# A change to a kernel

A Trainium2 kernel in raw Bass. Each change is traced through the code before it is run; then its result is given, and at the end why.

## The inputs

From the reference program:

~~~python
D_MODEL = 1024
BATCH = 1
SEQ = 512
DEPTH = 1
D_MIX = D_MODEL
D_REC = D_MIX // 2
D_ATT = D_MIX - D_REC
N_LRU_BLOCKS = 8
LRU_BLOCK = D_REC // N_LRU_BLOCKS
LRU_C = 8.0
CONV_WIDTH = 4
HEAD_DIM = 64
N_HEADS = D_ATT // HEAD_DIM
DILATED_PATTERNS = ((128, 1), (512, 4), (2048, 16))
ROPE_THETA = 10000.0
NORM_EPS = 1e-6
NEG_INF = -1e30
D_IN_PROJ = 2 * D_REC + 4 * D_ATT
SPLIT_IDX = (D_REC, 2 * D_REC, 2 * D_REC + D_ATT, 2 * D_REC + 2 * D_ATT, 2 * D_REC + 3 * D_ATT)
DEPTH_2 = 2
GRID_W = 64
CTX_LEN = 256
Q_BLOCK = 128
EPS = 1e-6
N_MOD = 6
A_HEADS = D_MODEL // 256
A_VDIM = 2 * HEAD_DIM
B_HEADS = D_MODEL // 128
B_KV_HEADS = B_HEADS // 4
B_GROUP = B_HEADS // B_KV_HEADS
A_Q = A_HEADS * 2 * HEAD_DIM
A_K = A_HEADS * 2 * HEAD_DIM
A_V = A_HEADS * A_VDIM
B_Q = B_HEADS * HEAD_DIM
B_K = B_KV_HEADS * HEAD_DIM
B_V = B_KV_HEADS * HEAD_DIM
EVEN_SPLITS = [A_Q, A_Q + A_K, A_Q + A_K + A_V, A_Q + A_K + A_V + B_Q, A_Q + A_K + A_V + B_Q + B_K]
MLA_NOPE = 64
def setup_inputs(seed=0):
    out = dict(first_inputs(seed))
    for name, value in second_inputs(seed + 1).items():
        if name != "x":
            out[name + "_2"] = value
    return out
def setup_inputs(seed=0):
    import zlib
    import numpy as np
    out = dict(_drawn_inputs(seed))
    spreads = {}
    factors = {'conv_b': 4.05,
     'b_rg_a': 8.0,
     'b_rg_x': 8.0,
     'b_ada_2': 4.578,
     'norm_mix_2': 3.808,
     'a_qk_norm_2': 6.244,
     'diff_lambda_2': 4.528,
     'a_subln_2': 2.972,
     'b_qk_norm_2': 8.0,
     'mla_q_norm_2': 8.0,
     'mla_kv_norm_2': 5.1,
     'mla_qk_norm_2': 8.0}
    for name, (base, spread) in spreads.items():
        noise = np.random.default_rng([zlib.crc32(name.encode()), seed]).standard_normal(out[name].shape)
        drawn = base * np.exp(spread * noise) if base else spread * noise
        out[name] = __import__('jax').numpy.asarray(drawn.astype(out[name].dtype))
    for name, factor in factors.items():
        out[name] = (out[name] * factor).astype(out[name].dtype)
    return out
~~~

## The kernel

This version passes the check below. Parts that the changes do not touch are left out, as marked.

~~~python
from contextlib import ExitStack
import numpy as np
import concourse.bass as bass
from concourse import mybir
ALU = mybir.AluOpType
ACT = mybir.ActivationFunctionType
F32 = mybir.dt.float32
FR = mybir.dt.float32r
I32 = mybir.dt.int32
U32 = mybir.dt.uint32
AX = mybir.AxisListType.X
D = 1024
NT = 512
NC = 256
NA = NT + NC
# ... lines 16 to 33 left out
def perm(k):
    return slice(512 * (k // 4) + k % 4, 512 * (k // 4) + 512, 4)
def constants():
    ident = np.eye(128, dtype=np.float32)
# ... lines 38 to 57 left out
    return {"k_ident": ident, "k_mask": mask.astype(np.float32), "k_sel": sel.reshape(128, 384), "k_inv": inv,
            "k_grid": grid(64), "k_gridm": grid(32)}
class Counts:
    def __init__(self, nc, ctx, known):
        self.nc, self.ctx, self.known = nc, ctx, known
        self.sems, self.n, self.found, self.bank = {}, {}, {}, {}
    def sem(self, name):
        if name not in self.sems:
            self.sems[name] = self.ctx.enter_context(self.nc.semaphore("s_" + name))
        return self.sems[name]
    def up(self, name, *key, by=1):
        n = self.n[name] = self.n.get(name, 0) + by
        self.found[(name, *key)] = n
        return self.sem(name), by
# ... lines 72 to 77 left out
class Engine:
    def __init__(self, name, engine, counts):
        self.name, self.e, self.c, self.seen = name, engine, counts, {}
    def up(self, name, *key, by=1):
        return self.c.up(name, *key, by=by)
# ... lines 83 to 86 left out
    def wait_ge(self, name, *key):
        if name == "read":
            b, v = self.c.bank[key]
            name = f"read{b}"
        elif name == "full":
            name = f"full{self.c.bank[key][0]}"
            v = self.c.value(name, key)
        else:
            v = self.c.value(name, key)
        if self.seen.get(name, 0) < v:
            self.e.wait_ge(self.c.sem(name), v)
            self.seen[name] = v
# ... lines 99 to 107 left out
        self.c.bank[label] = (b, n + 1)
        return b
    def full(self, *label):
        return self.e.up(f"full{self.c.bank[label][0]}", *label)
def program(nc, T, out, known):
    ctx = ExitStack()
    with ctx:
        C = Counts(nc, ctx, known)
        v, s, g, pe, sp = nc.vector, nc.scalar, nc.gpsimd, nc.tensor, nc.sync
        V, S, G, P, Q = (Engine("V", v, C), Engine("S", s, C), Engine("G", g, C), Engine("P", pe, C),
                         Engine("Q", sp, C))
        K = Banks(P, C)
# ... lines 120 to 127 stand in the diff
        RW = [ctx.enter_context(nc.sbuf_tensor(f"RW{i}", [128, 4096], FR)) for i in range(3)] + RWX
        PS = ctx.enter_context(nc.psum_tensor("PS", [128, 8, 512], F32))
        psf = PS[:].rearrange("p b n -> p (b n)")
        def bank(b):
            return PS[:, b, :]
        class Region:
            def __init__(self, kb, size):
                self.at, self.end = int(kb * 256), int((kb + size) * 256)
            def take(self, n, parts=128, dt=F32):
                a = AR[0:parts, self.at:self.at + n]
                self.at += n
                assert self.at <= self.end, (self.at, self.end)
                return a if dt == F32 else a.bitcast(dt)
        X = AR[:, 0:4096].rearrange("p (j d) -> p j d", j=4)
        CX = AR[:, 4096:6144].rearrange("p (j d) -> p j d", j=2)
        XALL = AR[:, 0:6144].rearrange("p (j d) -> p j d", j=6)
        GB = [AR[:, (24 + 4 * i) * 256:(28 + 4 * i) * 256] for i in range(4)]
        MS = Region(40, 4)
        RB0, RB1 = (AR[:, (44 + 4 * i) * 256:(48 + 4 * i) * 256] for i in range(2))
# ... lines 147 to 153 stand in the diff
        stats = MS.take(480)
        sl2 = MS.take(256).rearrange("p (k m) -> p k m", m=32)
        BCOL = MS.take(48).rearrange("p (a k) -> p a k", k=8)
        PCOL = MS.take(48).rearrange("p (k a) -> p k a", a=6)
        st_at = [0]
        def st(n):
            a = stats[:, st_at[0]:st_at[0] + n]
            st_at[0] += n
            assert st_at[0] <= 480
            return a
        ident, sel, mask, inv = M.take(128), M.take(384), M.take(512), M.take(32)
        gq, gm = M.take(256), M.take(192)
        rows = AR[0:NROWS, H0:H0 + 128]
        WAX = AR[:, H0 + 4096:H0 + 5120].rearrange("p (a c n) -> p a c n", a=2, c=4)
        pos_i = AR[0:4, H0 + 5120:H0 + 5248].bitcast(I32)
        pos_f = AR[0:4, H0 + 5248:H0 + 5376]
        dlam = AR[:, H0 + 5376:H0 + 5632]
        COL = M.take(NROWS)
        brows = AR[0:48, H0 + 128:H0 + 256]
        prows = AR[0:6, F0 + 8192:F0 + 9216]
        sl = AR[:, H0 + 5632:H0 + 5888].rearrange("p (k m) -> p k m", m=32)
        MC = {j: M.take(16).rearrange("p (k m) -> p k m", m=2) for j in (0, 1, 3, 4)}
        MG = {1: M.take(16).rearrange("p (k m) -> p k m", m=2), 4: M.take(16).rearrange("p (k m) -> p k m", m=2)}
        cosb, sinb = M.take(128).rearrange("p (j f) -> p j f", j=4), M.take(128).rearrange("p (j f) -> p j f", j=4)
        lamc = M.take(8)
        QP = [[M.take(128) for _ in range(2)] for _ in range(2)]
        wrt = M.take(128).rearrange("p (k e) -> p k e", e=16)
        IDX = M.take(16, 96, U32)
        GT = M.take(16)
        MSC = M.take(104)
        nlam = lamc[:, 5:6]
        def col(name, i=0, n=None):
# ... lines 186 to 192 stand in the diff
            LOADS.append((key, src))
        def cyc(key, src, shape, slots):
            add(key, src, shape, slots[rr[0] % len(slots)])
# ... lines 196 to 202 stand in the diff
                for h in range(2):
                    colchunk(("ada", l, j, h), w, j * 1024 + h * 512, j * 1024 + h * 512 + 512, slots)
# ... lines 205 to 211 stand in the diff
                expert_load("up", l, e)
                if e < 15:
                    expert_load("gate", l, e + 1)
                expert_load("down", l, e)
        ada_loads(-1, [0, 1], two + [2, 3])
        for i in range(6):
            colchunk(("win", i), T["w_in"][0], i * 512, i * 512 + 512, two)
        ada_loads(-1, [2], two)
        ada_loads(0, [0, 1, 2], two)
        for i in range(2):
            colchunk(("wout", i), T["w_out"][0], i * 512, i * 512 + 512, two)
        for i, (a, b) in enumerate(EVEN_CH):
            colchunk(("even", i), T["w_in_even_2"][0], a, b, two)
        for i in range(2):
            colchunk(("oute", i), T["w_out_even_2"][0], i * 512, i * 512 + 512, two)
        ada_loads(0, [3, 4], two)
        ada_loads(0, [5], three)
        ada_loads(1, [0], three)
        expert_loads(0)
        ada_loads(1, [1, 2], three)
        colchunk(("odd",), T["w_in_odd_2"][0], 0, 416, two)
# ... lines 233 to 235 left out
        for i in range(2):
            colchunk(("outo", i), T["w_out_odd_2"][0], i * 512, i * 512 + 512, two)
        ada_loads(1, [3, 4], two)
        ada_loads(1, [5], three)
        expert_loads(1)
        def weight(key):
            slot, _, (k, n) = LOAD_AT[key]
            return SLOT[slot][:, 0:k * n].rearrange("p (c n) -> p c n", c=k)
        def weight_wait(e, key):
            e.wait_ge(f"w{LOAD_AT[key][0]}", key)
        def slot_freed(e, slot, key):
# ... lines 247 to 249 left out
            elif kind == "win":
                e.wait_ge("full", "win", key[1], 3)
            elif kind == "wout":
                e.wait_ge("full", "mixb", 3, 1)
            elif kind == "even":
                e.wait_ge("full", "even", key[1], 3 if key[1] < 2 else 5)
            elif kind == "oute":
                e.wait_ge("full", "oute", key[1], 5)
            elif kind == "outo":
                e.wait_ge("full", "outo", key[1], 3)
            elif kind == "odd":
                e.wait_ge("full", "odd", 5)
            elif kind in ("qup", "kvup"):
                e.wait_ge("full", "pv", "o3", 15)
            elif key[1] == 0:
# ... lines 265 to 303 left out
                e.wait_ge("full", "adab", l, j, ada_groups(l, j)[-1][0], 1)
            else:
                e.wait_ge("full", "adat", l, j)
        def sp_bias(l, j):
            n = BIAS_ROW.index((l, j))
            Mm = 1 if l < 0 else 2
            if n:
                Q.wait_ge("read", "ada", *BIAS_ROW[n - 1], 1)
            else:
                Q.wait_ge("rb0", 0)
# ... lines 314 to 316 left out
            sp.dma_start(RB0[0:Mm, :], src).then_inc(*Q.up("bias", l, j, by=16))
# ... lines 318 to 329 left out
        def pe_ada_end(l, j, b):
# ... lines 331 to 340 left out
            else:
                K.fill(b, "adat", l, j)
                for k in range(8):
                    m = pe.matmul(bank(b)[:, 16 * k:16 * k + Mm],
                                  RB1[:, perm(k) if j > 2 else slice(128 * k, 128 * k + 128)], sel[:, 0:128 * Mm:128], start=True, stop=True)
# ... lines 346 to 431 left out
        def hT_wait(e, tag, c=7):
# ... lines 433 to 436 left out
            elif c:
                e.wait_ge("read", "hT", tag, c - 1, 0)
        def pe_hT(tag, behind=None):
            n = 0
            xn_wait(P, tag)
            for c in range(8):
                for pi, (j0, nj, m_) in enumerate(HTP[tag]):
                    b = K.fill(4 + n % 2, "hT", tag, c, pi)
                    n += 1
                    for j in range(nj):
                        m = pe.transpose(bank(b)[:, 128 * j:128 * j + 128],
                                         XN6[:, j0 + j, perm(c) if tag in ("m0", "m1") else
                                             slice(128 * c, 128 * c + 128)], ident)
# ... lines 450 to 502 left out
        def pool_attn(A):
            for i, u in enumerate(A.units):
                r_ = u["row"]
                if u["cell_before"]:
                    G.wait_ge("full", "sc", *u["cell_before"])
                u["ready"](G)
                G.wait_ge("qz", 0)
                g.tensor_copy(u["cell"][64 * r_:64 * r_ + 64, :], u["q"]).then_inc(*G.up("qp", A.tag, i))
        def pe_attn(A, fill=None):
            n = len(A.units)
            for step in range(n + 4):
# ... lines 514 to 529 left out
                if 0 <= i < n and not A.units[i].get("skip"):
# ... lines 531 to 536 left out
                    for k in range(A.units[i]["nk"] // 128):
                        m = pe.transpose(PS[:, 4 + k // 4, 128 * (k % 4):128 * (k % 4) + 128],
                                         pc[:, 128 * k:128 * k + 128], ident)
# ... lines 540 to 594 left out
        def dve_max(A, i):
            u = A.units[i]
            nk, p0 = u["nk"], 2 * (i % 2)
            nm = A.mx[:, i % 8:i % 8 + 1]
# ... lines 599 to 602 left out
            if A.masked:
                if i >= 4:
                    V.wait_ge("full", "tr", A.tag, i - 4)
                v.tensor_tensor_reduce(out=A.Pb[i % len(A.Pb)][:, 0:nk], in0=sc_, in1=mask[:, u["moff"]:u["moff"] + nk],
                                       scale=1.0, scalar=-3e38, op0=ALU.add, op1=ALU.max, accum_out=nm)\
                    .then_inc(*V.read("sc", A.tag, i))
                V.wait_ge("read", "sc", A.tag, i)
                v.tensor_scalar(nm, nm, -1.0, None, ALU.mult).then_inc(*V.up("mx", A.tag, i))
            else:
                v.tensor_reduce(nm, sc_, AX, ALU.max, negate=True).then_inc(*V.up("mx", A.tag, i))
# ... lines 613 to 620 left out
        def dve_attn(A, fill=None):
            n = len(A.units)
            for step in range(n + 4):
# ... lines 624 to 635 left out
                elif 0 <= i < n:
# ... lines 637 to 663 left out
        OUTP = {"oute": 6, "outo": 4}
        def ot_parts(nts):
            return [(c, j0, nj) for c in range(8) for (j0, nj) in ([(0, 4), (4, 2)] if nts == 6 else [(0, 4)])]
        def pe_outproj(key, O, OT):
            nts = OUTP[key]
            for k, (c, j0, nj) in enumerate(ot_parts(nts)):
                b = K.fill(4 + k % 2, "ot", key, k)
                for j in range(nj):
                    m = pe.transpose(bank(b)[:, 128 * j:128 * j + 128], O[:, j0 + j, 128 * c:128 * c + 128], ident)
# ... lines 673 to 687 left out
        def act_outproj(key, OT, scale_blk):
            for k, (c, j0, nj) in enumerate(ot_parts(OUTP[key])):
# ... lines 690 to 697 left out
        def dve_outproj(key, OT, scale_blk, tmps, l):
            nts = OUTP[key]
# ... lines 700 to 720 left out
        def pool_outproj(key, tmps):
            n = 0
            for h in range(2):
                for j in range(OUTP[key]):
                    dst = XALL[:, j, 512 * h:512 * h + 512]
                    G.wait_ge("read", key, h, j)
                    g.tensor_tensor(dst, dst, tmps[n % 2], ALU.add).then_inc(*G.up("res", key, n))
                    n += 1
        def res_wait(e, key):
            e.wait_ge("res", key, 2 * OUTP[key] - 1)
        def act_loads():
            s.dma_start(ident, T["k_ident"]).then_inc(*S.up("d0", "x", by=16))
            for name, k in ROWS:
# ... lines 734 to 736 left out
                elif len(src.shape) == 2:
# ... lines 738 to 740 left out
                s.dma_start(rows[ROW_AT[name]:ROW_AT[name] + k, :], src).then_inc(*S.up("d0", "x", by=16))
            for j in range(4):
                s.dma_start(X[:, j, :], T["x"][0, 128 * j:128 * j + 128, :]).then_inc(*S.up("d1", "x", by=16))
            s.dma_start(mask, T["k_mask"]).then_inc(*S.up("d1", "x", by=16))
            s.dma_start(inv, T["k_inv"][0].partition_broadcast(128)).then_inc(*S.up("d1", "x", by=16))
            s.dma_start(pos_i, T["positions"].rearrange("a (r q) -> (a r) q", q=128)).then_inc(*S.up("d1", "x", by=16))
            S.wait_ge("wax0", 0)
            for a, nm in enumerate(("w_rg_a", "w_rg_x")):
                for b in range(2):
                    s.dma_start(WAX[64 * b:64 * b + 64, a, :, 64 * b:64 * b + 64],
                                T[nm][0].rearrange("(c b) i j -> b i c j", b=2)[b]).then_inc(*S.up("d1", "x", by=16))
            for i, (nm, r) in enumerate((("a_qk_norm_2", 0), ("a_qk_norm_2", 1), ("b_qk_norm_2", 0),
                                         ("b_qk_norm_2", 1))):
                s.dma_start(gq[:, 64 * i:64 * i + 64], T[nm][0, r].partition_broadcast(128))\
                    .then_inc(*S.up("d1", "x", by=16))
            s.dma_start(gm, T["mla_qk_norm_2"][0].rearrange("a b -> (a b)").partition_broadcast(128))\
                .then_inc(*S.up("d1", "x", by=16))
            s.dma_start(dlam, T["diff_lambda_2"][0].rearrange("a b -> (a b)").partition_broadcast(128))\
                .then_inc(*S.up("d1", "x", by=16))
            for j in range(2):
                s.dma_start(CX[:, j, :], T["ctx_2"][0, 128 * j:128 * j + 128, :]).then_inc(*S.up("d1", "x", by=16))
        sa8, sa16, s16 = st(8), st(16), st(16)
        def sp_loads():
            for l in range(-1, 2):
                b_ = (T["b_ada"] if l < 0 else T["b_ada_2"][l:l + 1])
                sp.dma_start(brows[16 * l + 16:16 * l + 32, :], b_.rearrange("a (r q) -> (a r) q", q=128)[0:16, :])\
                    .then_inc(*Q.up("d2", "x", by=16))
                if l >= 0:
                    sp.dma_start(prows[2 * l:2 * l + 2, :],
                                 b_[:, 3072:5120].rearrange("a (r q) -> (a r) q", q=1024))\
                        .then_inc(*Q.up("d2", "x", by=16))
            sp.dma_start(prows[4:6, :], T["norm_ffn_2"]).then_inc(*Q.up("d2", "x", by=16))
            sp.dma_start(sel, T["k_sel"]).then_inc(*Q.up("d2", "x", by=16))
            sp.dma_start(GB[0], T["norm_post"][0].partition_broadcast(128)).then_inc(*Q.up("d2", "x", by=16))
        def pe_cols():
            P.wait_ge("d0", "x")
            K.fill(7, "col")
            pe.transpose(bank(7)[:, 0:NROWS], rows, ident[0:NROWS, 0:NROWS]).then_inc(*K.full("col"))
        def pe_bcols():
            P.wait_ge("d2", "x")
            K.fill(5, "bcol")
            pe.transpose(bank(5)[:, 0:48], brows, ident[0:48, 0:48]).then_inc(*K.full("bcol"))
            K.fill(4, "pcol")
            for k in range(8):
                m = pe.transpose(bank(4)[:, 6 * k:6 * k + 6], prows[:, perm(k)], ident[0:6, 0:6])
# ... lines 786 to 817 left out
        stg = [AR[:, XN0 + 1024 * i:XN0 + 1024 * i + 1024] for i in range(2)]
        norm_mem("n1")
        pcol = st(4)
        ang, kk, rr_ = (AR[:, XN0 + 2048 + 128 * i:XN0 + 2176 + 128 * i].rearrange("p (j f) -> p j f", j=4)
                        for i in range(3))
        e4, d4, s2_, pl, nba, nbx, sp8, nsp8 = (st(4) for _ in range(8))
        A1, A2, A3, A4, A5 = (AR[:, XN0 + o:XN0 + o + 512] for o in (2560, 3072, 3584, 4096, 4608))
        YT = [A2, A3]
        def pe_pos():
            P.wait_ge("pos", 0)
            K.fill(6, "pos")
            pe.transpose(bank(6)[:, 0:4], pos_f, ident[0:4, 0:4]).then_inc(*K.full("pos"))
# ... lines 830 to 1012 left out
        def pe_qk_turn(n, j):
            b = K.fill(6 + j % 2, "qk", n, j)
            P.wait_ge("rope", n, j)
            for c in range(4):
                m = pe.transpose(bank(b)[:, 128 * c:128 * c + 128], stg[j % 2][:, 128 * c:128 * c + 128], ident)
# ... lines 1018 to 1087 left out
        AT1 = Attn("a1", units, [AR[:, H0 + 512 * i:H0 + 512 * i + 512] for i in range(4)],
                   [AR[:, H0 + 2048 + 512 * i:H0 + 2560 + 512 * i] for i in range(2)], masked=True, fill=fills)
# ... lines 1090 to 1093 left out
        def pe_fill1(it):
            if it == ("lru", 0):
                pe_lru(3)
            if it[0] == "ada":
                _, l, j, h, k = it
# ... lines 1099 to 1160 left out
        def act_yb():
            S.wait_ge("full", "qk", 3, 3)
            for j in range(4):
                S.wait_ge("yb", j)
                s.activation(AR[:, XN0 + 512 * j:XN0 + 512 * j + 512], OO[:, j, :], ACT.Square,
                             accum_out=ssb[:, j:j + 1]).then_inc(*S.up("ybsq", j))
            act_rstd("yb")
        def pe_ybT():
            P.wait_ge("yb", "n", 3)
            for c in range(4):
                b = K.fill(4 + c % 2, "ybT", c)
                for j in range(4):
                    m = pe.transpose(bank(b)[:, 128 * j:128 * j + 128], OO[:, j, 128 * c:128 * c + 128], ident)
# ... lines 1174 to 1194 left out
        def act_wout():
            S.wait_ge("rs", "ya")
            for j in range(4):
                for h in range(2):
# ... lines 1199 to 1202 left out
                    s.activation(AR[:, XN0 + 2048 + 512 * h:XN0 + 2560 + 512 * h], dst, ACT.Square,
# ... lines 1204 to 1228 left out
        TBL = AR[:, XN0 + 4096:XN0 + 6144].rearrange("p (s j c f) -> p s j c f", s=4, j=4, c=2)
        gq4 = gq.rearrange("p (s f) -> p s f", s=4)
        STG = []
        for i in range(2):
            o_ = XN0 + 2048 * i
            STG.append((AR[:, o_:o_ + 512], AR[:, o_ + 512:o_ + 1024], AR[:, o_ + 1024:o_ + 1536],
                        AR[:, o_ + 1536:o_ + 1568]))
        def act_grid():
            S.wait_ge("full", "ybT", 3)
            s.dma_start(grid, T["k_grid"]).then_inc(*S.up("grid", "e", by=16))
# ... lines 1239 to 1282 left out
        def pe_even():
            nb_ = 0
            for kind, *ij in EVEN:
                if kind == "hT":
                    pe_hT("ne")
                elif kind == "mm":
# ... lines 1289 to 1299 left out
                elif kind == "ht":
# ... lines 1301 to 1304 left out
                    for k in range(4 if i < 4 else 2):
                        m = pe.transpose(bank(b)[:, 128 * k:128 * k + 128], U_[:, 128 * k:128 * k + 128], ident)
                    m.then_inc(*K.full("hturn", i, j))
        def act_even():
            S.wait_ge("full", "mixb", 3, 1)
            for kind, *ij in EVEN:
                if kind == "hT":
                    act_hT("ne")
                elif kind == "mm":
# ... lines 1314 to 1321 left out
                elif kind == "hn":
# ... lines 1323 to 1331 left out
                elif kind == "ht":
# ... lines 1333 to 1338 left out
        def dve_even():
            for kind, *ij in EVEN:
                if kind == "hT":
                    dve_hT("ne")
                elif kind == "hn":
# ... lines 1344 to 1384 left out
        Pb4 = [AR[:, H0 + 768 * i:H0 + 768 * i + 768] for i in range(4)]
        PTb = [AR[:, H0 + 3072 + 768 * i:H0 + 3840 + 768 * i] for i in range(2)]
# ... lines 1387 to 1410 left out
        sq = AR[:, H0 + 4608:H0 + 5120]
# ... lines 1412 to 1442 left out
        tmps = [AR[:, H0 + 512 * i:H0 + 512 * i + 512] for i in range(2)]
# ... lines 1444 to 1449 left out
        MLAST = {0: "oute", 1: "outo"}
        XDRAM = {0: T["x_rows"], 1: out.rearrange("a t d -> (a t) d")}
        def piece_list(l):
            return [(key, hf) for key, src in LOADS if key[0] in ("gate", "up", "down") and key[1] == l
                    for hf in range(2)]
        PIECES = {l: piece_list(l) for l in range(2)}
        PIECE_AT = {l: {p: i for i, p in enumerate(PIECES[l])} for l in range(2)}
        lt, tk = AR[0:16, H0 + 768:H0 + 1536], AR[0:48, H0:H0 + 512]
        vals, idxu = AR[0:48, H0 + 512:H0 + 576], AR[0:48, H0 + 576:H0 + 640].bitcast(U32)
        idxf = AR[0:48, H0 + 640:H0 + 704]
        def dims(l):
# ... lines 1461 to 1467 stand in the diff
            aF = RA[:, 0:16 * R + 64]
            XT = AR[:, H0 + 4864:H0 + 4864 + 8 * R].rearrange("p (k c) -> p k c", c=R)
            return xs, yo, ac, xF, aF, XT
        def hi_lo(a, nk, R):
# ... lines 1472 to 1478 stand in the diff
            return w[:, nk * hf:nk * hf + nk, :].rearrange("p k n -> p (k n)")
        def pe_route(l):
            parts = HTP[f"m{l}"]
            P.wait_ge("rt", l)
            for pi in range(len(parts)):
                K.fill(6 + pi, "route", l, pi)
            def route(c):
                hT_wait(P, f"m{l}", c)
                out_ = []
# ... lines 1488 to 1494 left out
        def pe_topk(l):
# ... lines 1496 to 1499 left out
            for j in range(nts):
                m = pe.transpose(bank(6)[:, 16 * j:16 * j + 16], lt[:, 128 * j:128 * j + 128], ident[0:16, 0:16])
# ... lines 1502 to 1505 left out
            for j in range(4):
                m = pe.transpose(bank(7)[0:16, 128 * j:128 * j + 128], aff[:, j, :], ident)
            m.then_inc(*K.full("tk", l, 0))
            if nts == 6:
                K.fill(6, "tk", l, 1)
                for j in range(2):
                    m = pe.transpose(bank(6)[0:16, 128 * j:128 * j + 128], aff[:, 4 + j, :], ident)
                m.then_inc(*K.full("tk", l, 1))
        def pe_idx(l):
            K.fill(7, "ix", l, 0)
            P.wait_ge("topk", l)
            pe.transpose(bank(7)[0:64, 0:16], idxf[0:16, :], ident[0:16, 0:16])
            pe.transpose(bank(7)[0:64, 16:32], vals[0:16, :], ident[0:16, 0:16]).then_inc(*K.full("ix", l, 0))
            if l == 0:
                K.fill(6, "ix", l, 1)
                pe.transpose(bank(6)[0:32, 32:48], idxf[32:48, 0:32], ident[32:48, 32:48])
                pe.transpose(bank(6)[0:32, 48:64], vals[32:48, 0:32], ident[32:48, 32:48])\
# ... lines 1523 to 1578 left out
                v.tensor_copy(IDX[64:96, :], bank(6)[0:32, 32:48]).then_inc(*V.up("idx", l, 1))
                v.tensor_copy(GT[64:96, :], bank(6)[0:32, 48:64]).then_inc(*V.read("ix", l, 1))
            else:
                V.wait_ge("read", "ix", l, 0)
                v.tensor_copy(GT[64:128, :], GT[0:64, :]).then_inc(*V.up("gt2", l))
        def idx_wait(e, l):
            e.wait_ge("idx", l, 1 - l)
        def act_split(l, i):
            if i >= len(PIECES[l]):
                return
# ... lines 1589 to 1599 stand in the diff
            if i >= len(PIECES[l]):
                return
            key, hf = PIECES[l][i]
            hi, lo = pair(i)
            V.wait_ge("hi", l, i)
            v.tensor_tensor(lo, raw_half(key, hf), hi.bitcast(F32), ALU.subtract).then_inc(*V.up("split", key, hf))
        def moe_order():
            o = [("turn_x", 0, 0), ("gate", 0, 0), ("gate", 0, 1), ("turn_x", 1, 0)]
            for e in range(16):
                o += [("up", e, 0), ("up", e, 1)]
# ... lines 1610 to 1618 left out
        def pe_experts(l):
            nts, R, Mc = dims(l)
            xs, yo, ac, xF, aF, XT = moe_mem(l)
            nb_ = 0
            def use(key, outs, op):
                for hf in range(2):
                    i = PIECE_AT[l][(key, hf)]
                    k0 = 4 * key[3] + 2 * hf
                    hi, lo = [a_.rearrange("p (k n) -> p k n", k=2) for a_ in pair(i)]
                    P.wait_ge("split", key, hf)
                    for k in range(2):
                        o_ = 2 * R * (k0 + k)
                        xh, xl = op[:, o_:o_ + Mc], op[:, o_ + R:o_ + R + Mc]
                        for n_, (st_, mv) in enumerate(((xl, hi), (xh, hi), (xh, lo))):
                            for q_, ob in enumerate(outs):
                                m = pe.matmul(bank(ob)[0:Mc, :], st_, mv[:, k, 512 * q_:512 * q_ + 512],
                                              start=(k0 + k == 0 and n_ == 0), stop=(k0 + k == 7 and n_ == 2))
# ... lines 1636 to 1647 stand in the diff
                    P.wait_ge("read", "up", l, e, 0)
                    P.wait_ge("read", "up", l, e, 1)
                    for hf in range(2):
                        nb_ += 1
                        b = K.fill(6 + nb_ % 2, "ta", l, e, hf)
                        for k in range(4):
                            m = pe.transpose(bank(b)[:, R * k:R * k + R], ac[e % 2][:, perm(4 * hf + k)],
                                             ident[0:R, 0:R])
                        m.then_inc(*K.full("ta", l, e, hf))
                else:
# ... lines 1658 to 1660 left out
                            K.fill(b0 + q_, kind, l, e, q_)
                    if kind == "down":
                        P.wait_ge("read", "ta", l, e, 0)
                        P.wait_ge("read", "ta", l, e, 1)
                    else:
                        P.wait_ge("xl", l, e)
                    use((kind, l, e, h), [b0, b0 + 1], aF if kind == "down" else xF[e % 2])
        def used_last(e_, l, kind, e):
            e_.wait_ge("used", l, PIECE_AT[l][((kind, l, e, 1), 1)])
        def act_experts(l):
# ... lines 1671 to 1677 stand in the diff
                    act_split(l, nsp + 1)
                    act_split(l, nsp + 2)
                    nsp += 2
                if kind == "turn_x":
                    mod_wait(S, f"m{l}")
                    idx_wait(S, l)
                    if e:
                        S.wait_ge("xl", l, e - 1)
                    for hf in range(2):
                        b = S.bank_of(("tx", l, e, hf))
                        S.wait_ge("full", "tx", l, e, hf)
                        for k in range(4):
                            for m_, (c0, c1) in enumerate(((0, 64), (64, 96))[0:1 + (R == 96)]):
                                t = s.activation(XT[:, 4 * hf + k, c0:c1], bank(b)[:, R * k + c0:R * k + c1],
                                                 ACT.Identity, bias=MC[3][:, 4 * hf + k, m_:m_ + 1],
                                                 scale=MG[4][:, 4 * hf + k, m_:m_ + 1])
                        t.then_inc(*S.read("tx", l, e, hf))
                    hi, lo = hi_lo(xF[e % 2], 8, R)
                    if e >= 2:
                        used_last(S, l, "up", e - 2)
                    S.wait_ge("read", "tx", l, e, 0)
                    S.wait_ge("read", "tx", l, e, 1)
                    s.copy(hi, XT).then_inc(*S.up("xh", l, e))
                if kind == "gate" and h == 1:
# ... lines 1702 to 1704 left out
                    s.activation(ac[e % 2], psf[0:R, 0:1024], ACT.Tanh, scale=0.5).then_inc(*S.up("th", l, e))
                if kind == "turn_a":
                    hi, lo = hi_lo(aF, 8, R)
                    if e:
                        used_last(S, l, "down", e - 1)
                    for hf in range(2):
                        S.wait_ge("full", "ta", l, e, hf)
                        s.copy(hi[:, 4 * hf:4 * hf + 4, :], bank(S.bank_of(("ta", l, e, hf)))[:, 0:4 * R]
                               .rearrange("p (k c) -> p k c", c=R)).then_inc(*S.up("ah", l, e, hf))
        def dve_experts(l):
# ... lines 1715 to 1726 stand in the diff
                    V.wait_ge("xh", l, e)
                    v.tensor_tensor(lo, XT, hi.bitcast(F32), ALU.subtract).then_inc(*V.up("xl", l, e))
                if kind == "gate" and h == 1:
                    V.wait_ge("th", l, e)
                    v.scalar_tensor_tensor(ac[e % 2][:, 0:512], ac[e % 2][:, 0:512], 1.0, bank(0)[0:R, :], ALU.add,
                                           ALU.mult).then_inc(*V.read("gate", l, e, 0))
                    v.scalar_tensor_tensor(ac[e % 2][:, 512:1024], ac[e % 2][:, 512:1024], 1.0, bank(1)[0:R, :], ALU.add,
                                           ALU.mult).then_inc(*V.read("gate", l, e, 1))
                if kind == "up" and h == 1:
                    used_last(V, l, "up", e)
                    V.wait_ge("read", "gate", l, e, 0)
                    V.wait_ge("read", "gate", l, e, 1)
                    v.scalar_tensor_tensor(ac[e % 2][:, 0:512], ac[e % 2][:, 0:512], 0.5, bank(2)[0:R, :], ALU.mult,
# ... lines 1740 to 1745 stand in the diff
                        V.wait_ge("ah", l, e, hf)
                        v.tensor_tensor(lo[:, 4 * hf:4 * hf + 4, :], bank(V.bank_of(("ta", l, e, hf)))[:, 0:4 * R]
                                        .rearrange("p (k c) -> p k c", c=R),
                                        hi[:, 4 * hf:4 * hf + 4, :].bitcast(F32), ALU.subtract)\
                            .then_inc(*V.read("ta", l, e, hf))
                if kind == "down" and h == 1:
                    used_last(V, l, "down", e)
                    V.wait_ge("read", "adab", l, 5, 3, 1)
                    if e >= 2:
                        V.wait_ge("scat", l, e - 2)
                    for hf in range(2):
# ... lines 1757 to 1764 stand in the diff
            nb_ = 0
            for kind, e, h in moe_order():
# ... lines 1767 to 1775 stand in the diff
                    b = K.fill(6 + nb_ % 2, "ta", 1, e)
                    P.wait_ge("read", "up1", e)
                    for c in range(4):
                        m = pe.transpose(bank(b)[:, 128 * c:128 * c + 128], ac1[e % 2][:, c::4], ident)
                    m.then_inc(*K.full("ta", 1, e))
                else:
                    b = {"gate": 0, "up": 2, "down": 4}[kind] + e % 2
                    if h == 0:
                        K.fill(b, kind + "1", e)
                    if kind == "down":
# ... lines 1786 to 1790 left out
                    for c in range(4):
                        op = aF1[e % 2][:, c, 64 * h:64 * h + 64] if kind == "down" else xF1[e % 2][:, 4 * h + c, :]
# ... lines 1793 to 1797 left out
        def act_experts1():
            for kind, e, h in moe_order():
# ... lines 1800 to 1805 left out
                if kind == "turn_a":
# ... lines 1807 to 1809 left out
                    s.copy(aF1[e % 2], bank(S.bank_of(("ta", 1, e))).rearrange("p (k c) -> p k c", c=128))\
                        .then_inc(*S.read("ta", 1, e))
        def dve_experts1():
# ... lines 1813 to 1816 left out
            for kind, e, h in moe_order():
                if kind == "turn_x":
                    if e >= 2:
                        V.wait_ge("used1", ("up", 1, e - 2, 1))
                    V.wait_ge("full", "tx", 1, e)
                    v.tensor_tensor(xF1[e % 2], bank(V.bank_of(("tx", 1, e))).rearrange("p (k c) -> p k c", c=64),
                                    MG[4][:, :, 0:1].broadcast_to([128, 8, 64]), ALU.mult).then_inc(*V.read("tx", 1, e))
                    V.wait_ge("read", "tx", 1, e)
                    v.tensor_tensor(xF1[e % 2], xF1[e % 2], MC[3][:, :, 0:1].broadcast_to([128, 8, 64]), ALU.add)\
# ... lines 1826 to 1838 left out
                        V.wait_ge("scat", 1, e - 2)
                    b = V.bank_of(("down1", e))
                    for q_ in range(2):
                        p_ = slice(64 * q_, 64 * q_ + 64)
                        t = v.scalar_tensor_tensor(yo[e % 2][:, 512 * q_:512 * q_ + 512], bank(b)[p_, :], GT[p_, e:e + 1],
                                                   GB[3][p_, 512 * q_:512 * q_ + 512], ALU.mult, ALU.mult)
                    t.then_inc(*V.read("down1", e))
        def pool_experts(l):
            nts, R, Mc = dims(l)
            xs, yo, ac, xF, aF, XT = moe_mem(l)
# ... lines 1849 to 1859 stand in the diff
                    G.wait_ge("read", "down", l, e, 1)
                else:
                    G.wait_ge("read", "down1", e)
                G.wait_ge("xw", l)
                if e:
# ... lines 1865 to 1875 stand in the diff
            if l:
                S.wait_ge("full", "route", 0, 0)
                S.wait_ge("full", "route", 0, 1)
            s.dma_start(wrt.rearrange("p (h c) e -> p h (c e)", h=2), T["w_router_2"][l].rearrange("(h p c) e -> p h (c e)", h=2, c=4)).then_inc(*S.up("rt", l, by=16))
            res_wait(S, MLAST[l])
            S.wait_ge("full", "ot", MLAST[l], len(ot_parts(OUTP[MLAST[l]])) - 1)
            act_norm(tag)
            act_hT(tag)
            act_aff(l)
            s.preload_act_table_set("exp_and_others")
            act_experts1() if l else act_experts(l)
        def dve_moe(l):
            tag = f"m{l}"
            res_wait(V, MLAST[l])
# ... lines 1890 to 1909 left out
        def sp_moe(l):
            nts = dims(l)[0]
            xn_wait(Q, f"m{l}")
            sp.dma_start(T["h_rows"][0:128 * nts, :].rearrange("(j p) d -> p j d", p=128), XN6[:, 0:nts, :])\
                .then_inc(*Q.up("hw", l, by=16))
            res_wait(Q, MLAST[l])
            sp.dma_start(XDRAM[l].rearrange("(j p) d -> p j d", p=128), XALL[:, 0:nts, :])\
                .then_inc(*Q.up("xw", l, by=16))
# ... lines 1918 to 1929 left out
        gmt = AR[:, XN0 + 5504:XN0 + 5760]
        raw = AR[:, XN0:XN0 + 2496].rearrange("p (j n) -> p j n", j=6)
        junk = AR[:, XN0 + 2496:XN0 + 2752]
        ss = st(18)
        rstd_mem("odd", 18)
        def act_gmt():
            S.wait_ge("full", "hT", "no", 7, 0)
            S.wait_ge("full", "hT", "no", 7, 1)
            s.dma_start(gmt, T["k_gridm"]).then_inc(*S.up("grid", "o", by=16))
# ... lines 1939 to 1953 left out
        def pe_odd():
# ... lines 1955 to 1965 left out
            for c in range(2):
                b = K.fill(4 + c, "cq", c)
                for j in range(4):
                    m = pe.transpose(bank(b)[:, 128 * j:128 * j + 128], raw[:, j, 128 * c:128 * c + 128], ident)
                m.then_inc(*K.full("cq", c))
            for i, (j0, nj) in enumerate(((0, 4), (4, 2))):
                b = K.fill(6 + i, "ck", i)
                for j in range(nj):
                    m = pe.transpose(bank(b)[:, 128 * j:128 * j + 128], raw[:, j0 + j, 256:384], ident)
# ... lines 1975 to 2026 left out
        STM = [(AR[:, o_:o_ + 512], AR[:, p_:p_ + 384], AR[:, p_ + 384:p_ + 512], AR[:, p_ + 512:p_ + 544])
               for o_, p_ in ((XN0 + 4096, XN0 + 4608), (H0 + 4608, H0 + 5120), (F0 + 15808, XN0 + 5152))]
# ... lines 2029 to 2039 left out
        def pe_up(gi, i):
            if 0 <= i - 3 < 10:
# ... lines 2042 to 2047 left out
                for h in range(4):
                    m = pe.transpose(bank(b)[0:96, 128 * h:128 * h + 128], U_[:, 96 * h:96 * h + 96], ident)
# ... lines 2050 to 2155 left out
        def pool_up(gi, i):
            k = i - 1
            if 0 <= k < 10 and not UP[k][1]:
                j = UP[k][0]
                A_, U_, W_, q_ = STM[(10 * gi + k) % 3]
                grp_free(G, gi)
                G.wait_ge("read", "up", gi, k)
                g.tensor_copy(GRP[gi % 2][2][:, j, :].rearrange("p (h f) -> p h f", h=4),
                              A_.rearrange("p (h f) -> p h f", h=4)[:, :, 64:128]).then_inc(*G.up("upv", gi, j))
                G.wait_ge("kr", 5)
                G.wait_ge("upr", gi, k)
                g.tensor_copy(U_.rearrange("p (h f) -> p h f", h=4)[:, :, 64:96],
                              krn[:, j, :].unsqueeze(1).broadcast_to([128, 4, 32])).then_inc(*G.up("upk", gi, k))
# ... lines 2169 to 2311 left out
        def gpsimd():
            g.memset(WAX, 0.0).then_inc(*G.up("wax0", 0))
            g.memset(sl, 0.0).then_inc(*G.up("slz"))
            g.memset(sl2, 0.0).then_inc(*G.up("slz", 0))
            g.memset(RB0, 0.0).then_inc(*G.up("rb0", 0))
# ... lines 2317 to 2326 left out
        def sync():
            for i, (key, src) in enumerate(LOADS):
                slot, no, (k, n) = LOAD_AT[key]
                if i == 1:
                    sp_loads()
                    Q.wait_ge("d0", "x")
                if key[0] == "ada" and key[3] == 1 and key[2] in (2, 5):
                    sp_bias(key[1], key[2])
                if key == ("ada", 1, 0, 1):
                    sp_moe(0)
                if key == ("gate", 1, 0, 1):
                    sp_moe(1)
                if key == ("ada", 1, 2, 1):
                    Q.wait_ge("scat", 0, 15)
                    sp.dma_start(XALL, T["x_rows"].rearrange("(j p) d -> p j d", p=128))\
# ... lines 2342 to 2347 stand in the diff
                    slot_freed(Q, slot, users[slot][no - 1])
                dst = SLOT[slot][:, 0:k * n]
                sp.dma_start(dst if len(src.shape) == 2 else dst.rearrange("p (c n) -> p c n", c=k), src).then_inc(*Q.up(f"w{slot}", key, by=16))
            Q.wait_ge("scat", 1, 15)
        tensor()
        vector()
        scalar()
        gpsimd()
        sync()
        return C.found
# ... lines 2358 to 2362 left out
def declare(nc, inputs):
    arrays, T = {}, {}
    for name, a in [(n, inputs[n]) for n in _INS] + list(constants().items()):
        a = np.ascontiguousarray(a)
        arrays[f"in_{name}_dram"] = a
        T[name] = nc.dram_tensor(f"in_{name}_dram", a.shape, mybir.dt.from_np(a.dtype), kind="ExternalInput").ap()
    out = nc.dram_tensor("out_0_dram", (1, NT, D), F32, kind="ExternalOutput").ap()
    T["h_rows"] = nc.dram_tensor("h_rows", (NA, D), F32, kind="Internal").ap()
    T["x_rows"] = nc.dram_tensor("x_rows", (NA, D), F32, kind="Internal").ap()
# ... lines 2372 to 2376 left out
    T, out, arrays = declare(count, inputs)
    known = program(count, T, out, None)
    nc = _bacc.Bacc("TRN2", target_bir_lowering=False, num_devices=1)
    T, out, arrays = declare(nc, inputs)
# ... lines 2381 to 2383 left out
~~~

## The check

Each version is built for the chip and then run in the instruction-level simulator with its race detector on. The run must end, and the outputs must be finite and agree with the reference within bounds. A version can fail by a data race, a semaphore race, a deadlock, NaN or inf, wrong values, a read of memory that it has not written, or a refusal by the build. The simulator fills memory that was never written with NaN and refuses most reads of bytes that still belong to an earlier tile.

## Change 1, to the kernel above

~~~diff
--- before.py
+++ after.py
@@ -120,8 +120,8 @@
         arena = nc.sbuf_tensor("AR", [128, 207 * 256], F32)
         AR = arena.__enter__()
         arena.__exit__(None, None, None)
-        RWX = [ctx.enter_context(nc.sbuf_tensor(f"RW{i}", [128, 4096], FR)) for i in (3, 4)]
-        ctx.enter_context(nc.sbuf_tensor("gap0", [128, 55 * 256], F32))
+        RWX = [ctx.enter_context(nc.sbuf_tensor("RW3", [128, 4096], FR))]
+        ctx.enter_context(nc.sbuf_tensor("gap0", [128, 71 * 256], F32))
         RX = ctx.enter_context(nc.sbuf_tensor("RX", [128, 3200], FR))
         RA = ctx.enter_context(nc.sbuf_tensor("RA", [128, 1664], FR))
         ctx.enter_context(nc.sbuf_tensor("gap1", [128, 40 * 256 - 4864], F32))
@@ -147,7 +147,7 @@
         M = Region(52, 11)
         XN0, H0, F0 = 63 * 256, 87 * 256, 111 * 256
         SLOT = [AR[:, (175 + 16 * i) * 256:(191 + 16 * i) * 256] for i in range(2)]
-        SLOT += [AR[:, (111 + 16 * i) * 256:(127 + 16 * i) * 256] for i in range(4)]
+        SLOT += [AR[:, (111 + 16 * i) * 256:(127 + 16 * i) * 256] for i in range(4)] + [AR[:, 16 * 256:32 * 256]]
         XN6 = AR[:, XN0:XN0 + 24 * 256].rearrange("p (j d) -> p j d", j=6)
         HT6 = AR[:, H0:H0 + 24 * 256].rearrange("p (c t) -> p c t", c=8)
         HT4 = AR[:, H0:H0 + 16 * 256].rearrange("p (c t) -> p c t", c=8)
@@ -186,7 +186,7 @@
             a = ROW_AT[name] + i
             return COL[:, a:a + (n or 1)]
         LOADS, LOAD_AT, rr = [], {}, [0]
-        users = [[] for _ in range(6)]
+        users = [[] for _ in range(7)]
         def add(key, src, shape, slot):
             LOAD_AT[key] = (slot, len(users[slot]), shape)
             users[slot].append(key)
@@ -196,7 +196,7 @@
             rr[0] += 1
         def colchunk(key, w, n0, n1, slots):
             cyc(key, w[:, n0:n1].rearrange("(c p) n -> p c n", p=128), (w.shape[0] // 128, n1 - n0), slots)
-        three, two, six = [0, 1, 2], [0, 1], [0, 1, 2, 3, 4, 5]
+        three, two, four, six = [0, 1, 2], [0, 1], [0, 1, 2, 6], [0, 1, 2, 3, 4, 5]
         def ada_loads(l, js, slots):
             w = T["w_ada"][0] if l < 0 else T["w_ada_2"][l]
             for j in js:
@@ -205,7 +205,7 @@
         def expert_load(nm, l, e):
             for h in range(2):
                 src = T[f"w_exp_{nm}_2"][l, e, h * 512:h * 512 + 512, :].rearrange("(p c) n -> p (c n)", c=4)
-                cyc((nm, l, e, h), src, (4, 1024), six if l else three)
+                cyc((nm, l, e, h), src, (4, 1024), six if l else four)
         def expert_loads(l):
             expert_load("gate", l, 0)
             for e in range(16):
@@ -1461,7 +1461,7 @@
             return (6, 96, 96) if l == 0 else (4, 64, 128)
         def moe_mem(l):
             R = dims(l)[1]
-            xs = [AR[0:R, XN0 + 1024 * i:XN0 + 1024 * i + 1024] for i in range(2)]
+            xs = [AR[0:R, o:o + 1024] for o in (XN0, XN0 + 1024, 32 * 256)]
             yo = [AR[0:R, XN0 + 2048 + 1024 * i:XN0 + 3072 + 1024 * i] for i in range(2)]
             ac = [AR[0:R, XN0 + 4096 + 1024 * i:XN0 + 5120 + 1024 * i] for i in range(2)]
             xF = [RX[:, 1600 * i:1600 * i + 16 * R + 64] for i in range(2)]
@@ -1472,7 +1472,7 @@
             q_ = a[:, 0:2 * nk * R].rearrange("p (k s c) -> p k s c", s=2, c=R)
             return q_[:, :, 0, :], q_[:, :, 1, :]
         def pair(i):
-            return RW[i % 5][:, 0:2048], RW[i % 5][:, 2048:4096]
+            return RW[i % 4][:, 0:2048], RW[i % 4][:, 2048:4096]
         def raw_half(key, hf):
             w = weight(key)
             nk = w.shape[1] // 2
@@ -1589,11 +1589,11 @@
             key, hf = PIECES[l][i]
             if i < 3:
                 S.wait_ge("full", MLAST[l], 1, OUTP[MLAST[l]] - 1)
-            elif i < 5:
+            elif i < 4:
                 S.wait_ge("xw", l)
                 S.wait_ge("read", MLAST[l], 1, OUTP[MLAST[l]] - 1)
             else:
-                S.wait_ge("used", l, i - 5)
+                S.wait_ge("used", l, i - 4)
             weight_wait(S, key)
             s.copy(pair(i)[0], raw_half(key, hf)).then_inc(*S.up("hi", l, i))
         def dve_split(l, i):
@@ -1636,12 +1636,12 @@
                     m.then_inc(*P.up("used", l, i))
             for kind, e, h in moe_order():
                 if kind == "turn_x":
-                    P.wait_ge(f"gath{e % 2}", l, e)
+                    P.wait_ge(f"gath{e % 3}", l, e)
                     for hf in range(2):
                         nb_ += 1
                         b = K.fill(6 + nb_ % 2, "tx", l, e, hf)
                         for k in range(4):
-                            m = pe.transpose(bank(b)[:, R * k:R * k + R], xs[e % 2][:, perm(4 * hf + k)],
+                            m = pe.transpose(bank(b)[:, R * k:R * k + R], xs[e % 3][:, perm(4 * hf + k)],
                                              ident[0:R, 0:R])
                         m.then_inc(*K.full("tx", l, e, hf))
                 elif kind == "turn_a":
@@ -1671,7 +1671,7 @@
             nts, R, Mc = dims(l)
             xs, yo, ac, xF, aF, XT = moe_mem(l)
             nsp = 0
-            for nsp in range(5):
+            for nsp in range(4):
                 act_split(l, nsp)
             for kind, e, h in moe_order():
                 if kind in ("gate", "up", "down"):
@@ -1715,12 +1715,13 @@
             nts, R, Mc = dims(l)
             xs, yo, ac, xF, aF, XT = moe_mem(l)
             nsp = 0
-            for nsp in range(5):
+            for nsp in range(4):
                 dve_split(l, nsp)
             for kind, e, h in moe_order():
                 if kind in ("gate", "up", "down"):
                     dve_split(l, nsp + 1)
-                    dve_split(l, nsp + 2)
+                    if (kind, h) != ("up", 1):
+                        dve_split(l, nsp + 2)
                     nsp += 2
                 if kind == "turn_x":
                     hi, lo = hi_lo(xF[e % 2], 8, R)
@@ -1740,6 +1741,7 @@
                                            ALU.mult).then_inc(*V.read("up", l, e, 0))
                     v.scalar_tensor_tensor(ac[e % 2][:, 512:1024], ac[e % 2][:, 512:1024], 0.5, bank(3)[0:R, :],
                                            ALU.mult, ALU.mult).then_inc(*V.read("up", l, e, 1))
+                    dve_split(l, nsp)
                 if kind == "turn_a":
                     hi, lo = hi_lo(aF, 8, R)
                     for hf in range(2):
@@ -1757,8 +1759,8 @@
                         v.scalar_tensor_tensor(yo[e % 2][:, 512 * hf:512 * hf + 512], bank(4 + hf)[0:R, :],
                                                GT[0:R, e:e + 1], GB[3][0:R, 512 * hf:512 * hf + 512], ALU.mult,
                                                ALU.mult).then_inc(*V.read("down", l, e, hf))
-        xF1 = [AR[:, H0 + 2048 + 512 * i:H0 + 2560 + 512 * i].rearrange("p (k c) -> p k c", c=64) for i in range(2)]
-        aF1 = [AR[:, H0 + 3072 + 512 * i:H0 + 3584 + 512 * i].rearrange("p (k c) -> p k c", c=128) for i in range(2)]
+        xF1 = [AR[:, H0 + 3584 + 512 * i:H0 + 4096 + 512 * i].rearrange("p (k c) -> p k c", c=64) for i in range(2)]
+        aF1 = [AR[:, H0 + 4608 + 512 * i:H0 + 5120 + 512 * i].rearrange("p (k c) -> p k c", c=128) for i in range(2)]
         ac1 = [AR[:, XN0 + 4096 + 512 * i:XN0 + 4608 + 512 * i] for i in range(2)]
         def pe_experts1():
             xs = moe_mem(1)[0]
@@ -1767,9 +1769,9 @@
                 if kind == "turn_x":
                     nb_ += 1
                     b = K.fill(6 + nb_ % 2, "tx", 1, e)
-                    P.wait_ge(f"gath{e % 2}", 1, e)
+                    P.wait_ge(f"gath{e % 3}", 1, e)
                     for k in range(8):
-                        m = pe.transpose(bank(b)[:, 64 * k:64 * k + 64], xs[e % 2][:, perm(k)], ident[0:64, 0:64])
+                        m = pe.transpose(bank(b)[:, 64 * k:64 * k + 64], xs[e % 3][:, perm(k)], ident[0:64, 0:64])
                     m.then_inc(*K.full("tx", 1, e))
                 elif kind == "turn_a":
                     nb_ += 1
@@ -1849,11 +1851,11 @@
             def gather(e):
                 idx_wait(G, l)
                 G.wait_ge("hw", l)
-                if e >= 2:
-                    G.wait_ge("full", "tx", l, e - 2, *([1] if l == 0 else []))
-                g.indirect_dma_start(xs[e % 2], None, T["h_rows"],
+                if e >= 3:
+                    G.wait_ge("full", "tx", l, e - 3, *([1] if l == 0 else []))
+                g.indirect_dma_start(xs[e % 3], None, T["h_rows"],
                                      bass.IndirectOffsetOnAxis(ap=IDX[0:R, e:e + 1], axis=0))\
-                    .then_inc(*G.up(f"gath{e % 2}", l, e, by=16))
+                    .then_inc(*G.up(f"gath{e % 3}", l, e, by=16))
             def scatter(e):
                 if l == 0:
                     G.wait_ge("read", "down", l, e, 0)
@@ -1865,11 +1867,12 @@
                     G.wait_ge("scat", l, e - 1)
                 g.indirect_dma_start(XDRAM[l], bass.IndirectOffsetOnAxis(ap=IDX[0:R, e:e + 1], axis=0), yo[e % 2], None,
                                      compute_op=ALU.add).then_inc(*G.up("scat", l, e, by=16))
-            gather(0)
-            gather(1)
+            G.wait_ge("read", MLAST[l], 1, OUTP[MLAST[l]] - 1)
+            for e in range(3):
+                gather(e)
             for e in range(16):
-                if e < 14:
-                    gather(e + 2)
+                if e < 13:
+                    gather(e + 3)
                 scatter(e)
         def act_moe(l):
             tag = f"m{l}"
@@ -2342,6 +2345,8 @@
                         .then_inc(*Q.up("xr", 0, by=16))
                 if slot == 2 and key[0:2] in (("ada", 0), ("ada", 1)) or key[0:2] in (("gate", 0), ("up", 0)):
                     Q.wait_ge("full", "oute", 1, 5)
+                if slot == 6:
+                    Q.wait_ge("xw", 0)
                 if slot >= 2 and key[0:3] == ("ada", 1, 5) or key[0:2] in (("gate", 1), ("up", 1)):
                     Q.wait_ge("full", "outo", 1, 3)
                 if no:
~~~

### Trace

1. The hunks in order.
 - RW4 goes and gap0 grows from 55 to 71 KiB.
 - SLOT gains entry 6 at AR 16..32 KiB; `users` has 7 lists.
 - List `four` is added, and layer-0 expert loads cycle through it.
 - `xs` gets a third buffer at 32 KiB.
 - `pair` becomes modulo 4. Waits in `act_split` become `i < 4` and `used, i - 4`, and the prologues run 4 splits.
 - The PE takes `gath{e % 3}` and `xs[e % 3]` in both layers.
 - In `dve_experts`, the second split of the (up, 1) step moves behind the two `up` reads.
 - `xF1` and `aF1` move to H0+3584..5632.
 - The pool gathers three ahead, with a leading wait on `read MLAST`.
 - Q waits `xw, 0` for each load in slot 6.

2. Layout. RW3 covers 0..16 KiB, and gap0 then ends at 16+71 = 87 KiB, so RX stays at H0 = 87, as before (32+55). RX 12.5 plus RA 6.5 ends at 106, and gap1 of 40-19 = 21 ends at 127. RW0..2 therefore stay at 127, 143 and 159, ending at 175. No tensor shifts. Slot 2 at 111..127 stays clear of them.

3. Does slot 6 (16..32 KiB) overwrite live data? It covers CX (16..24), GB[0] and GB[1].
 - CX is part of XALL, which the layer-0 norm reads and the `xw` DMA copies out.
 - `sp_moe(0)` runs at key ("ada",1,0,1), before the expert loads. It does `xn_wait(Q, "m0")`, then the h_rows DMA of all six XN6 blocks, then `res_wait`, then the `xw` DMA.
 - Q has thus seen the finished normalised rows, whose inputs were the XALL reads. `Q.wait_ge("xw", 0)` adds that the copy has landed.
 - GB[0] and GB[1] may be scales of the oute projection. `res` needs `read oute`, so those reads are over. RW4 lay over the same 16 KiB through this phase, so nothing else alive can have lain there.
 The overwrite is ordered.

4. The end of slot 6's life. The XALL reload waits `Q.wait_ge("scat", 0, 15)`. That scatter waited `read down 15`, which follows the last matmul, which waited `split`. Each split on V waited `hi` from S. Both raw readers are ahead of the reload. Later GB writes by V or S sit behind the same chain.

5. Reuse of slot 6 and its semaphore. For `no > 0` Q calls `slot_freed`; the body of the branch for layer-0 experts is left out, but it is keyed by `key[1] == 0`, the layer, and the keys are unchanged. S waits `w6` for each key before its `hi`, and the next load follows the release, so two loads on `w6` do not mix.

6. Load order and deadlock. 96 expert loads go round four slots. Each waits at most for the load four back in the same slot, or for the prior `ada` user. The `xw` wait is for a DMA already issued on Q with its own waits met. The count `rr` advances as before, so slots of the later `ada` loads are unchanged.

7. Split ring on S. The prologue does pieces 0..3 and leaves nsp = 3. Step s does pieces 4+2s and 5+2s, which wait used 2s and 2s+1, the pieces the PE consumes in step s. At s = 0: pieces 4, 5 wait used 0, 1. At s = 50: 104, 105 wait 100, 101. At s = 95: 194 and 195 are beyond the 192 pieces and return. Piece 3 goes to RW3 over X and waits `xw` and the last `read`. The old ring also waited for used 2s and 2s+1 here.

8. Split ring on V, the moved call. In step (up, 1), V does 4+2s, skips 5+2s, and sets nsp to 5+2s. After both `up` reads it calls `dve_split(l, nsp)`, which is 5+2s. No piece is missed or doubled, and `split` increments stay in piece order. Can this block? PE step s needs pieces 2s and 2s+1, split at step s-2. `turn_a` waits `read up`, issued before the moved split. Piece 5+2s needs `used` 2s+1, which V has already waited through `used_last(V, l, "up", e)`. PE step s+2 gets its pieces in time. No cycle forms.

9. Does V overwrite a `lo` half still read? V waits `hi` i, S waited `used` i-4, and that increment sits on the PE's matmul. Closed by those two waits.

10. Gathers. Prologue 0, 1, 2; then gather(e+3) for e = 0..12, reaching 15. Gather 3 waits `full tx 0`, gather 15 waits `full tx 12`. The PE waits `gath{e%3}` before reading, so each wait on gath0 is met by one in-flight DMA. Scatter e stays behind gather e+3, which needs only turn_x of e; `moe_order` puts that before up e, so no cycle. The indirect DMA and the offsets keep their form.

11. Is 32..36 KiB free for xs[2]? It is GB[2], a likely projection scale. The new `read MLAST` wait covers the last outproj reads in both layers. GB[3], read by down, lies at 36..40. The ada(1,2) load comes after the experts, so its block is written later. The assignment of GB[2] itself is left out; no printed line writes or reads it during the experts. XALL ends at 24 KiB and MS begins at 40.

12. Moved xF1 (H0+3584..4608) and aF1 (H0+4608..5632). Old content includes HT4 chunk 7 and attention scratch. V writes xF1 after `full tx 1 e`; the PE finishes matmuls in order (the Trainium skill, TensorE page), so the route reads of HT are done. aF1 is written after `full ta 1 e`, later still. XT at H0+4864 belongs to layer 0 only; `sl` begins at H0+5632 and is untouched; `lt`, `tk`, `idxf` end at H0+1536. Sizes: 8*64 = 512 and 4*128 = 512, matching the spacing.

13. Builder checks. Two semaphores are new, `w6` and `gath2`; the total cannot be formed, and 2 is small against the 256 on the core, of which some are reserved. Shape (4,1024) fills 4096 words = 16 KiB, the size of slot 6.

14. Weighing. The riskiest new access is the weight DMA into 16..32 KiB, closed by `xn_wait` in `sp_moe` and `Q.wait_ge("xw", 0)`; next is xs[2] over GB[2], closed by the wait on the last outproj read. What stays open is hidden use of GB[2]. The forecast is a pass.

Verdict before the run: it passes the check (chance of passing: 83 in 100).

### Result

The version passed the check.

## Why change 1 passed

A near version failed with a data race:

~~~text
RaceCondition: Single-core race (core 0)
WRITE(RX) without proper synchronization with prior op WRITE(AR) that updates s_gath2 to 16, but this WRITE only waited on s_gath2 >= 0. The prior op is SDMA packets on SWDGE queue 0 (qPoolDynamic) engines 0,1,2,3,4,5,6,7,8,9,10,11,12,13,14,15 (#2 on engine 0).
Prior Instruction I-17185 :  PL DMACopy out=[dt.float32@AR_set+23808:[[52992, 96], [1, 1024]]] in=[dt.float32@h_rows_set:[[1024, 768], [1, 1024]], dt.uint32@AR_set+15910:[[52992, 96], [1, 1]], R[Pool_last_index_17183]] queue=qPoolDynamic mode=Copy oob_is_err=True cce_op=AluOpType.bypass single_packet=False ant_dge_precooked=False  update:S[s_gath2]+=16
[cut]
~~~

From that version to this one (the hunks that bear on the fault; 4 others are left out):

~~~diff
--- before.py
+++ after.py
@@ -1462,5 +1462,5 @@
         def moe_mem(l):
             R = dims(l)[1]
-            xs = [AR[0:R, o:o + 1024] for o in (XN0, XN0 + 1024, H0 + 1536, H0 + 2560)]
+            xs = [AR[0:R, o:o + 1024] for o in (XN0, XN0 + 1024, 32 * 256)]
             yo = [AR[0:R, XN0 + 2048 + 1024 * i:XN0 + 3072 + 1024 * i] for i in range(2)]
             ac = [AR[0:R, XN0 + 4096 + 1024 * i:XN0 + 5120 + 1024 * i] for i in range(2)]
~~~

The pass depends most on where the third gather buffer lies. RW3 takes 16 KiB and `gap0` takes 71 KiB, so RX starts at 87 KiB, the same place as `H0`, and runs for 3200 words.

The near version put `xs[2]` at `H0 + 1536`. `H0` is 22272, so that is word 23808, the AR offset printed in the message. It covers RX words 1536 to 2560. In layer 0, `xF[1]` starts at RX word 1600, and its hi and lo halves together are 1536 words. The gather buffer of expert 2 therefore shares bytes with `xF[1]`, expert 1's operand. The message shows a WRITE(RX) that "only waited on s_gath2 >= 0". Its instruction is cut; it is likely a write of `xF[1]`. The gather is the prior operation, and the later write did not wait for its completion on `s_gath2`.

Here `xs` ends in `32 * 256`. Those 4 KiB lie over `gap0`, where no RX or RA operand sits. They are the bytes of `GB[2]`, so `G.wait_ge("read", MLAST[l], 1, OUTP[MLAST[l]] - 1)` holds the gathers until the last projection read. Reuse is held by `G.wait_ge("full", "tx", l, e - 3, ...)`. The rule, from the code and the message, is that two tensors on the same bytes need an order, here by a wait, between a DMA's write of one and an engine's write of the other.

The trace in hindsight. The forecast was right. Step 11 decided it, with the layout of step 2: `xs[2]` lies at 32 to 36 KiB while RX starts at 87 KiB. The trace never compared the gather buffer with `xF` in RX directly, which is the conflict that broke the near version, but its two placements exclude it.



Step 3 leans on the unprinted `xn_wait`, step 4 on unprinted later GB writes, step 5 on the body of `slot_freed`, step 10 on the rest of `moe_order`, and step 11 on the unprinted filling and use of `GB[2]`. The result settles these doubts for the simulator only; no chip run is shown.

To carry over. When a rotating DMA buffer is added inside an overlaid arena, compute its word range against every tensor placed over the arena, and check that its first write waits for the last reader of the bytes it takes.
